# A change to a kernel

A Trainium2 kernel in raw Bass for eight cores. Each change is traced through the code before it is run; then its result is given, and at the end why.

## The inputs

From the reference program:

~~~python
D_MODEL = 1024
BATCH = 8
SEQ = 2048
DEPTH = 1
DEC_BATCH = 128
DEC_SEQ = 1
PAST_LEN = 16384
PAGE_SIZE = 128
EXPAND = 2
D_MIX = EXPAND * D_MODEL
D_POOL = D_MIX // 2
D_RET = D_MIX - D_POOL
POOL_WINDOWS = (2, 4, 8, 16)
N_POOL_GROUPS = len(POOL_WINDOWS)
POOL_GROUP = D_POOL // N_POOL_GROUPS
POOL_BUF = max(POOL_WINDOWS) - 1
N_HEADS = 8
HEAD_DIM = D_RET // N_HEADS
D_IN_PROJ = 2 * D_POOL + 4 * D_RET
N_META = 16
CHUNK = 128
ROPE_BASE = 10000.0
EPS = 1e-6
kernel_name = "hymba_pool_retention_step"
def setup_inputs(seed: int = 0) -> dict:
    key = jax.random.key(seed)
    ks = jax.random.split(key, 12)
    f32 = jnp.float32
    nrm = jax.random.normal
    return {
        "x_prompt": nrm(ks[0], (BATCH, SEQ, D_MODEL), f32),
        "x_sample": nrm(ks[1], (DEC_BATCH, DEC_SEQ, D_MODEL), f32),
        "state_ret": nrm(ks[2], (DEPTH, DEC_BATCH, N_HEADS, HEAD_DIM, HEAD_DIM), f32),
        "state_pool": nrm(ks[3], (DEPTH, DEC_BATCH, POOL_BUF, D_POOL), f32),
        "meta_tokens": nrm(ks[4], (N_META, D_MODEL), f32),
        "norm_w": 1.0 + 0.1 * nrm(ks[5], (DEPTH, D_MODEL), f32),
        "w_in": nrm(ks[6], (DEPTH, D_MODEL, D_IN_PROJ), f32) * D_MODEL ** -0.5,
        "w_pool": nrm(ks[7], (DEPTH, N_POOL_GROUPS, POOL_GROUP, POOL_GROUP), f32) * POOL_GROUP ** -0.5,
        "pool_scale": 1.0 + 0.1 * nrm(ks[8], (DEPTH, D_POOL), f32),
        "ret_norm_w": 1.0 + 0.1 * nrm(ks[9], (DEPTH, D_RET), f32),
        "w_out": nrm(ks[10], (DEPTH, D_MIX, D_MODEL), f32) * D_MIX ** -0.5,
        "final_norm_w": 1.0 + 0.1 * nrm(ks[11], (D_MODEL,), f32),
    }
~~~

## The kernel

This version passes the check below. Parts that the changes do not touch are left out, as marked.

~~~python
from contextlib import ExitStack
import numpy as np
import concourse.bass as bass
import concourse.mybir as mybir
from concourse.bass_utils import run_bass_kernel_spmd
F32 = mybir.dt.float32
BF16 = mybir.dt.bfloat16
ALU = mybir.AluOpType
AF = mybir.ActivationFunctionType
D = 1024
NH = 8
HD = 128
SEQ = 2048
NMETA = 16
NS = 16
PAST = 16384
EPS = 1e-6
NT = SEQ // 128
ENGS = ["pe", "act", "dve", "pool", "sp"]
WINS = (2, 4, 8, 16)
GAM = [1.0 - 2.0 ** (-5.0 - h) for h in range(NH)]
class Bank:
    def __init__(self):
        self.i = None
        self.users = []
class Task:
    def __init__(self, eng, fn, reads, writes, sem, cost, size, bias):
        self.eng, self.fn, self.reads, self.writes = eng, fn, list(reads), list(writes)
        self.sem, self.cost, self.size, self.bias = sem, cost, size, bias
        self.pre, self.suc = set(), set()
        self.queue, self.qsuc = None, []
class Prog:
    def __init__(self, nc):
        self.nc = nc
        self.tasks = []
        self.streams = {e: [] for e in ENGS}
        self.cnt = {}
        self.waited = {e: {} for e in ENGS}
        self.last_w = {}
        self.readers = {}
        self.stack = ExitStack()
        self.sems = {}
        self.heads = {}
    def sb(self, name, shape, dt):
        return self.stack.enter_context(self.nc.sbuf_tensor(name, list(shape), dt))
    def ps(self, name, shape, dt):
        return self.stack.enter_context(self.nc.psum_tensor(name, list(shape), dt))
    def op(self, eng, fn, reads=(), writes=(), sem=None, cost=0.2, size=0, bias=0.0, queue=None):
        t = Task(eng, fn, reads, writes, sem, cost, size, bias)
        if queue is not None:
            t.queue = self.heads.get(queue)
            self.heads[queue] = t
        self.tasks.append(t)
        return t
# ... lines 55 to 80 left out
    def lag(self, p, t):
        if p.size:
            return 2.0 + p.size / HBM
        if p.eng == "pe":
            return 0.06 if t.eng == "pe" else 0.25
        return 0.07
    def outside(self, b):
        first = b.users[0]
        last = max(u.i for u in b.users)
# ... lines 90 to 102 left out
    def schedule(self):
# ... lines 104 to 138 left out
        while len(done) < len(tasks):
            pick = None
            for e in ENGS:
# ... lines 142 to 157 left out
                s, t = max((c for c in cand if c[0] <= lo + SLACK[e]), key=lambda c: (c[1].rank, -c[1].i))
                if pick is None or s < pick[0]:
                    pick = (s, t)
            s, t = pick
            if t.takes is not None:
                t.takes.i = bank_at(t)[1]
                owner[t.takes.i] = t.takes
            ready[t.eng].discard(t)
            t.start = s
            free[t.eng] = s + t.cost
            t.end = s + t.cost
            if t.size:
                q = t.eng
                o = "pool" if q == "sp" else "sp"
                at = max(t.end, wire[q])
                both = max(0.0, min(wire[o] - at, 2 * t.size / HBM))
                wire[q] = at + t.size / HBM + both / 2
                if q == "sp":
                    wire[o] += both / 2
                t.end = wire[q] + 1.9
            done.add(t)
            order.append(t)
            for n in t.qsuc:
# ... lines 181 to 197 left out
    def place(self, t):
        def name(b):
            return "b%d" % b.i if isinstance(b, Bank) else b
        eng, sem = t.eng, t.sem
# ... lines 202 to 204 left out
        deps = {}
        def add(ev):
            if ev is not None and deps.get(ev[0], 0) < ev[1]:
                deps[ev[0]] = ev[1]
# ... lines 209 to 214 left out
        if eng == "pool" and sem is None:
            add(("pool", self.cnt.get("pool", 0)))
        w = self.waited[eng]
        for k, v in deps.items():
            if w.get(k, 0) < v:
                self.streams[eng].append(("wait", k, v))
                w[k] = v
        newv = self.cnt.get(semkey, 0) + inc
        self.cnt[semkey] = newv
        self.streams[eng].append(("ins", t.fn, semkey, inc))
        ev = (semkey, newv)
# ... lines 226 to 230 left out
    def finish(self):
        for k, v in self.cnt.items():
            if self.waited["sp"].get(k, 0) < v:
                self.streams["sp"].append(("wait", k, v))
                self.waited["sp"][k] = v
    def emit(self):
        nc = self.nc
        for k in self.cnt:
            self.sems[k] = self.stack.enter_context(nc.semaphore("s_" + k))
        block = self.stack.enter_context(nc.Block())
        def run(e, name):
            for item in self.streams[name]:
                if item[0] == "wait":
                    e.wait_ge(self.sems[item[1]], item[2])
                else:
                    _, fn, semkey, inc = item
                    fn(e).then_inc(self.sems[semkey], inc)
        @block.tensor
        def _(e):
            run(e, "pe")
        @block.scalar
        def _(e):
            run(e, "act")
        @block.vector
        def _(e):
            run(e, "dve")
        @block.gpsimd
        def _(e):
            run(e, "pool")
        @block.sync
        def _(e):
            run(e, "sp")
HBM = 320e3
MARGIN = 0.4
SLACK = {"pe": 0.15, "act": 0.1, "dve": 0.1, "pool": 0.05, "sp": 0.05}
def c_pe(n, cols):
    return n * (max(cols / 2400.0, 0.025) + 0.0025)
def c_act(n, cols, ptr=0, acc=0):
    c = 0.186 + cols * 0.000833 + 0.093 * ptr + 0.21 * acc
    return c + (n - 1) * (c - 0.105)
def c_dve(n, cols, rate=1.0, ptr=0):
    c = 0.150 + cols / (960.0 * rate) + 0.06 * ptr
    return c + (n - 1) * (c - 0.075)
class Buf:
    def __init__(self, ap, k):
        self.ap = ap
        self.k = list(k)
TX = 4
NG = 4
WORD = (10, 11, 6, 7, 8, 9, 4, 5, 2, 3, 0, 1)
def build_program():
    nc = bass.Bass("TRN2", target_bir_lowering=False)
    def din(name, shape):
        return nc.dram_tensor(name, list(shape), F32, kind="ExternalInput").ap()
    def dout(name, shape):
        return nc.dram_tensor(name, list(shape), F32, kind="ExternalOutput").ap()
# ... lines 287 to 291 left out
    w_in = din("w_in", [12, 128, 8 * 512])
    w_pool = din("w_pool", [4, 256, 256])
    pool_scale = din("pool_scale", [1, D])
# ... lines 295 to 300 left out
    ys = dout("ys", [NS, D])
# ... lines 302 to 305 left out
    P = Prog(nc)
    TM = 48
    w_in_bf = P.sb("w_in_bf", [128, 12, 8, 512], BF16)
    w_out_bf = P.sb("w_out_bf", [128, 16, D], BF16)
    w_pool_bf = P.sb("w_pool_bf", [128, 2048], BF16)
    pack = P.sb("pack", [128, 496], F32)
    normw = pack[:, 0:8]
    retwc = pack[:, 8:16]
    dec = pack[:, 16:48]
    ident = pack[:, 48:112].bitcast(BF16)
    mask = pack[:, 112:176].bitcast(BF16)
    band = pack[:, 176:496].bitcast(BF16)
    finw_b = P.sb("finw_b", [128, D], F32)
# ... lines 319 to 327 left out
    hnT_t = P.sb("hnTs", [128, 2 * D], BF16)
# ... lines 329 to 337 left out
    yT_t = P.sb("yT", [128, 2 * D], BF16)
    S_f32 = P.sb("S_f32", [128, D], F32)
    S_bf = P.sb("S_bf", [128, D], BF16)
    scr = P.sb("scr", [128, 4 * D], BF16)
# ... lines 342 to 347 left out
    Qm = P.sb("Qm", [128, 256], BF16)
    ss_x = P.sb("ss_x", [128, 4], F32)
    rs_x = P.sb("rs_x", [128, 4], F32)
    ss_r = P.sb("ss_r", [128, 8], F32)
    rs_r = P.sb("rs_r", [128, 8], F32)
    ss_f = P.sb("ss_f", [128, 3], F32)
    rs_f = P.sb("rs_f", [128, 1], F32)
    ss_s = P.sb("ss_s", [128, 1], F32)
    rs_s = P.sb("rs_s", [128, 1], F32)
    pp = P.ps("pp", [128, 4096], F32)
    ppb = pp[:].bitcast(BF16)
    def bk(b):
        return pp[:, b.i * 512:(b.i + 1) * 512]
    def bkb(b):
        return ppb[:, b.i * 1024:(b.i + 1) * 1024]
    def wo(i):
        return Buf(w_out_bf[:, i, :], ["wo%d" % i, "wo%db" % i])
    def wof(i):
        return Buf(w_out_bf[:, i, :].bitcast(F32), ["wo%d" % i, "wo%db" % i])
    def wof2(i):
        return Buf(w_out_bf[:, i:i + 2, :].rearrange("p a b -> p (a b)").bitcast(F32),
                   ["wo%d" % i, "wo%db" % i, "wo%d" % (i + 1), "wo%db" % (i + 1)])
    def sck(a, n):
        return ["sc%d%s" % (i, z) for i in range(a, a + n) for z in ("", "h")]
    def sc(a, n):
        return Buf(scr[:, a * 512:(a + n) * 512], sck(a, n))
    def scy(a):
        return Buf(scr[:, a * 512:(a + 4) * 512], sck(a, 4))
    def scf(a, n):
        return Buf(scr[:, a * 512:(a + n) * 512].bitcast(F32), sck(a, n))
    xA = Buf(xA_t[:, :], ["xA", "xAs", "xAm", "xAh"])
# ... lines 379 to 384 left out
    def nextF():
        fs = Fsets[Fmode[0]]
        fr[0] += 1
        return fs[fr[0] % len(fs)]
    WOK = ["wo%d%s" % (i, z) for i in range(16) for z in ("", "b")]
    yTk = ["yT%d" % i for i in range(8)]
    hnb = Buf(hn_t[:, :], ["hn"])
    ryb = Buf(ry_t[:, :], ["ryA", "ryB"])
    hnT = {0: Buf(xrb[:, 1024:1024 + 8 * TM], ["xr2"]), 3: Buf(xrb[:, 0:1024], ["xr0", "xr1"]),
           1: Buf(hnT_t[:, 0:D], ["hnT0"]), 2: Buf(hnT_t[:, D:2 * D], ["hnT1"])}
    hnT[4] = Buf(F0_t[:, 512:1024].bitcast(BF16), ["f0b"])
    for t in range(5, NT + 1):
        hnT[t] = Buf(hnT_t[:, (t % 2) * D:(t % 2 + 1) * D], ["hnT%d" % (t % 2)])
    uB = {0: Buf(uM_t[:, :], ["uMA", "uMB"])}
    plB = {}
    for t in range(1, NT + 1):
        uB[t] = Buf(u_t[:, (t % 2) * D:(t % 2 + 1) * D], ["u%dA" % (t % 2), "u%dB" % (t % 2)])
        plB[t] = wo(15) if t <= 3 else Buf(pl_t[:, :], ["W0A", "W0B"])
# ... lines 403 to 405 left out
    GB = {}
# ... lines 407 to 421 left out
    Sinb = [scf(2 * i, 2) for i in range(3)]
    Sbf = sc(6, 1)
    Rh = sc(7, 1)
    uniq = [0]
    def dma(eng, out, in_, reads, writes, nbytes, sem=None, bias=0.0, queue=None):
        if sem is None:
            uniq[0] += 1
            sem = "d_u%d" % uniq[0]
        return P.op(eng, lambda e: e.dma_start(out=out, in_=in_), reads=reads, writes=writes, sem=sem,
                    cost=0.9 if eng == "pool" else 0.5, size=nbytes, bias=bias, queue=queue)
    def tT(t):
        return 128 if t else TM
    def wk(blk):
        return ["win%d" % blk, "win%dd" % blk, "win%da" % blk]
    def load_w(blk):
        dma("pool", w_in_bf[:, blk, :, :].rearrange("p a b -> p (a b)"), w_in[blk], [], wk(blk), 1 << 21, queue="w")
    def load_w_out(b):
        dma("pool", w_out_bf[:, b * 4:(b + 1) * 4, :].rearrange("p a b -> p (a b)"), w_out[b], [], ["wo%d%s" % (i, z) for i in range(4 * b, 4 * b + 4) for z in ("", "b")], 1 << 21, queue="w")
    def fold_w(blk):
        for eng, k0 in (("dve", 0), ("act", 4)):
            def f(e, eng=eng, k0=k0):
                r = None
                for kc in range(k0, k0 + 4):
                    w = w_in_bf[:, blk, kc, :]
                    s = normw[:, kc:kc + 1]
                    if eng == "act":
                        r = e.activation(out=w, in_=w, func=AF.Copy, scale=s)
                    else:
                        r = e.tensor_scalar(out=w, in0=w, scalar1=s, scalar2=None, op0=ALU.mult)
                return r
            P.op(eng, f, reads=["normw", "win%d" % blk], writes=["win%d%s" % (blk, eng[0])],
                 cost=1.1 if eng == "dve" else c_act(4, 512, ptr=1))
    def fold_w_out():
        for a in (8, 12):
            def f(e, a=a):
                r = None
                for kc in range(a, a + 4):
                    w = w_out_bf[:, kc, :]
                    r = e.tensor_scalar(out=w, in0=w, scalar1=retwc[:, kc - 8:kc - 7], scalar2=None, op0=ALU.mult)
                return r
            P.op("dve", f, reads=["retwc"] + WOK[2 * a:2 * a + 8], writes=WOK[2 * a:2 * a + 8], cost=c_dve(4, D, 4))
    def rstd(ss, rs, c0, n, r0, r1, inv_n, ssk, rsk, i0=None):
        i0 = r0 if i0 is None else i0
        P.op("dve", lambda e: e.tensor_scalar(out=rs[r0:r1, c0:c0 + n], in0=ss[i0:i0 + r1 - r0, c0:c0 + n], scalar1=inv_n,
                                              scalar2=EPS, op0=ALU.mult, op1=ALU.add), reads=[ssk], writes=[rsk],
             cost=0.17)
        P.op("pool", lambda e: e.tensor_tensor(out=rs[r0:r1, c0:c0 + n], in0=rs[r0:r1, c0:c0 + n],
                                               in1=nh[r0:r1, 0:n], op=ALU.pow), reads=[rsk, "nh"], writes=[rsk],
             cost=0.45 + 0.13 * n)
    def load_x(t, dst, queue=None):
        dma("pool" if queue else "sp", dst.ap, x[(t - 1) * 128:t * 128, :], [], dst.k, 1 << 19,
            None if queue or dst is not xA else "d_xA", queue=queue)
    def load_cs(t, queue=None):
        T = tT(t)
        dma("pool" if queue else "sp", csB[t].ap[:T, :], c_cs[t, 0:T, :], [], csB[t].k, 1 << 16,
            None if queue else "d_cs%d" % (t % 4), queue=queue)
    def A1(t, xb, hb):
        T = tT(t)
        c = t % 4
        P.op("act", lambda e: e.activation(out=hb.ap[:T, :], in_=xb.ap[:T, :], func=AF.Square,
                                           accum_out=ss_x[:T, c:c + 1]), reads=xb.k, writes=hb.k + ["ss_x%d" % c],
             cost=c_act(1, D, acc=1))
        rstd(ss_x, rs_x, c, 1, 0, T, 1.0 / D, "ss_x%d" % c, "rs_x%d" % c)
        P.op("dve", lambda e: e.tensor_scalar(out=hb.ap[:T, :], in0=xb.ap[:T, :], scalar1=rs_x[:T, c:c + 1],
                                              scalar2=None, op0=ALU.mult), reads=xb.k + ["rs_x%d" % c], writes=hb.k,
             cost=0.76)
    def tr_mm(T, src):
        b = Bank()
        def tr(e):
            r = None
            for c in range(8):
                r = e.transpose(out=bkb(b)[:, c * T:(c + 1) * T], in_=src.ap[:T, c * 128:(c + 1) * 128],
                                identity=ident[:T, :T])
            return r
        P.op("pe", tr, reads=src.k + ["ident"], writes=[b], cost=c_pe(8, T))
        return b
    def dtr(src, dst, dk, sem):
        P.op("sp", lambda e: e.dma_start_transpose(out=dst.rearrange("p (c t) -> p c t", c=8), in_=src.ap),
             reads=src.k, writes=dk, sem=sem, cost=0.6, size=1 << 19)
    def A2(t, hb):
        T = tT(t)
        d = hnT[t]
        if t > NG:
            dtr(hb, d.ap, d.k, "d_th%d" % (t % 2))
            return
        b = tr_mm(T, hb)
        def ev(e):
            r = None
            for kc in range(8):
                r = e.tensor_scalar(out=d.ap[:, kc * T:(kc + 1) * T], in0=bkb(b)[:, kc * T:(kc + 1) * T],
                                    scalar1=normw[:, kc:kc + 1], scalar2=None, op0=ALU.mult)
            return r
        P.op("dve", ev, reads=[b, "normw"], writes=d.k, cost=c_dve(8, T))
    def pj_mm(t, c0):
        T = tT(t)
        h = hnT[t]
        b = Bank()
        def mm(e):
            r = None
            for kc in range(8):
                r = e.matmul(bk(b)[:T, :], lhsT=h.ap[:, kc * T:(kc + 1) * T],
                             rhs=w_in_bf[:, c0 // 512, kc, :], start=(kc == 0), stop=(kc == 7))
            return r
        P.op("pe", mm, reads=h.k + wk(c0 // 512), writes=[b], cost=c_pe(8, 512))
        return b
    def gp_mm(t, fcs):
        T = tT(t)
        h = hnT[t]
        b = Bank()
        def mm(e):
            r = None
            for i, fc in enumerate(fcs):
                for kc in range(8):
                    r = e.matmul(bk(b)[:, i * T:(i + 1) * T], lhsT=w_in_bf[:, 2 + fc // 4, kc, fc % 4 * 128:(fc % 4 + 1) * 128],
                                 rhs=h.ap[:, kc * T:(kc + 1) * T], start=(kc == 0), stop=(kc == 7))
            return r
        P.op("pe", mm, reads=h.k + wk(2 + fcs[0] // 4), writes=[b], cost=c_pe(32, T))
        return b
    def act_ev(dst, dk, src, sk, n, func=AF.Copy):
        P.op("act", lambda e: e.activation(out=dst() if callable(dst) else dst, in_=src(), func=func),
             reads=sk, writes=dk, cost=c_act(1, n))
    def rotary(t, which, hh):
        T = tT(t)
        b = pj_mm(t, (2 if which == "q" else 3) * D + hh * 512)
        Fa, Fb = nextF()
        dslot = (0 if t else 2) if which == "q" else (1 if t else 3)
        def ev(e):
            r = None
            for i in range(4):
                h = 4 * hh + i
                r = e.activation(out=Fa.ap[:T, i * 128:(i + 1) * 128], in_=bk(b)[:T, i * 128:(i + 1) * 128],
                                 func=AF.Copy, scale=dec[:T, dslot * 8 + h:dslot * 8 + h + 1])
            return r
# ... lines 555 to 562 left out
        def rot(e):
            e.scalar_tensor_tensor(out=f1[:, :, 0, :], in0=f0[:, :, 1, :], scalar=-1.0, in1=sinb,
                                   op0=ALU.mult, op1=ALU.mult)
            return e.tensor_tensor(out=f1[:, :, 1, :], in0=f0[:, :, 0, :], in1=sinb, op=ALU.mult)
# ... lines 567 to 571 left out
    def p_u(t):
        T = tT(t)
        for hh in range(2):
            b = pj_mm(t, hh * 512)
            sl = slice(hh * 512, (hh + 1) * 512)
            if t in (0, NT):
                R = NS if t == 0 else 128
# ... lines 579 to 585 left out
    def p_gp(t):
        T = tT(t)
        for hh in range(2):
            b = gp_mm(t, range(4 * hh, 4 * hh + 4))
            if t:
                act_ev(sgB[t].ap[:, hh * 512:(hh + 1) * 512], [sgB[t].k[hh]], lambda b=b: bk(b), [b], 512, AF.Silu)
            else:
                act_ev(sgps[:, hh * 64:(hh + 1) * 64].rearrange("p (f s) -> p f s", f=4), ["sgps"],
                       lambda b=b: bk(b)[:, 0:4 * T].rearrange("p (f s) -> p f s", f=4)[:, :, 0:NS], [b], 64, AF.Silu)
    def p_v(t):
        T = tT(t)
        for hh in range(2):
            b = pj_mm(t, 4 * D + hh * 512)
            act_ev(vB[t].ap[:T, hh * 512:(hh + 1) * 512], [vB[t].k[hh]], lambda b=b: bk(b)[:T, :], [b], 512)
    def p_gr(t):
        for hh in range(2):
            b = pj_mm(t, 5 * D + hh * 512)
            sl = slice(hh * 512, (hh + 1) * 512)
            if t:
                act_ev(GB[t].ap[:, sl], [GB[t].k[hh]], lambda b=b: bk(b), [b], 512, AF.Silu)
            else:
                act_ev(vM_t[64:64 + NS, sl], ["Gs"], lambda b=b: bk(b)[0:NS, :], [b], 512, AF.Silu)
    qTb = Buf(qT_t[:, :], ["qT"])
    kTb = Buf(kT_t[:, :], ["kT"])
    W0k = ["W0A", "W0B"]
    def tr_to(t, src, dst, sem):
        if t >= TX:
            dtr(src, dst.ap, dst.k, sem)
            return
        b = tr_mm(128, src)
        act_ev(dst.ap, dst.k, lambda: bkb(b), [b], D)
    def att_dS(t):
        kb, vb = kdB[t], vB[t]
        r0, r1 = (0, 128) if t else (32, 32 + NMETA)
        out = []
        for g in range(2):
            b = Bank()
            def mm(e, b=b, g=g):
                r = None
                for i in range(4):
                    h = 4 * g + i
                    r = e.matmul(bk(b)[:, i * 128:(i + 1) * 128], lhsT=kb.ap[r0:r1, h * 128:(h + 1) * 128],
                                 rhs=vb.ap[r0:r1, h * 128:(h + 1) * 128], start=True, stop=True)
                return r
# ... lines 630 to 632 left out
    def att(t):
        tr_to(t, qdb, qTb, "d_tq")
        tr_to(t, kdB[t], kTb, "d_tk")
        for g, tag in ((0, "A"), (1, "B")):
            b = Bank()
            def mm(e, b=b, g=g):
                r = None
                for i in range(4):
                    h = 4 * g + i
                    r = e.matmul(bk(b)[:, i * 128:(i + 1) * 128], lhsT=kTb.ap[:, h * 128:(h + 1) * 128],
                                 rhs=qTb.ap[:, h * 128:(h + 1) * 128], start=True, stop=True)
                return r
            P.op("pe", mm, reads=qTb.k + kTb.k, writes=[b], cost=c_pe(4, 128))
            def ev(e, b=b, g=g):
                r = None
                for i in range(4):
                    h = 4 * g + i
                    r = e.scalar_tensor_tensor(out=W0[:, h * 128:(h + 1) * 128], in0=bk(b)[:, i * 128:(i + 1) * 128],
                                               scalar=float(GAM[h] ** -128.0), in1=mask[:, :],
                                               op0=ALU.mult, op1=ALU.mult)
                return r
# ... lines 654 to 656 left out
        for g, tag in ((0, "A"), (1, "B")):
            b = Bank()
            def mm(e, b=b, g=g):
                r = None
                for i in range(4):
                    h = 4 * g + i
                    o = bk(b)[:, i * 128:(i + 1) * 128]
                    e.matmul(o, lhsT=W0[:, h * 128:(h + 1) * 128], rhs=vb.ap[:, h * 128:(h + 1) * 128],
                             start=True, stop=False)
                    r = e.matmul(o, lhsT=qTb.ap[:, h * 128:(h + 1) * 128], rhs=S_bf[:, h * 128:(h + 1) * 128],
                                 start=False, stop=True)
                return r
# ... lines 669 to 672 left out
            def upd(e, b=b, g=g):
                r = None
                for i in range(4):
                    h = 4 * g + i
                    r = e.scalar_tensor_tensor(out=S_f32[:, h * 128:(h + 1) * 128], in0=S_f32[:, h * 128:(h + 1) * 128],
                                               scalar=float(GAM[h] ** 128.0), in1=bk(b)[:, i * 128:(i + 1) * 128],
                                               op0=ALU.mult, op1=ALU.add)
                return r
# ... lines 681 to 685 left out
            def sq(e, b=b, g=g):
                r = None
                for i in range(4):
                    h = 4 * g + i
                    r = e.activation(out=ry_t[:, h * 128:(h + 1) * 128], in_=bk(b)[:, i * 128:(i + 1) * 128],
                                     func=AF.Square, accum_out=ss_r[:, h:h + 1])
                return r
            P.op("act", sq, reads=[b], writes=["ry" + tag, "ss_r" + tag], cost=c_act(4, 128, acc=1))
            rstd(ss_r, rs_r, 4 * g, 4, 0, 128, 1.0 / HD, "ss_r" + tag, "rs_r" + tag)
            def gate(e, b=b, g=g):
                r = None
                for i in range(4):
                    h = 4 * g + i
                    r = e.scalar_tensor_tensor(out=ry_t[:, h * 128:(h + 1) * 128], in0=bk(b)[:, i * 128:(i + 1) * 128],
                                               scalar=rs_r[:, h:h + 1], in1=gb.ap[:, h * 128:(h + 1) * 128],
                                               op0=ALU.mult, op1=ALU.mult)
                return r
# ... lines 703 to 712 left out
    def s_copy(g):
        tag = "AB"[g]
        P.op("dve", lambda e: e.tensor_copy(out=S_bf[:, g * 512:(g + 1) * 512], in_=S_f32[:, g * 512:(g + 1) * 512]),
             reads=["S_f32" + tag], writes=["S_bf" + tag], cost=c_dve(1, 512, 2))
    def pool(t):
        ucur, upr = uB[t], uB[t - 1]
        po = 576 if t == 1 else 512
        yb, sg, pl = yTB[t], sgB[t], plB[t]
        for hh in range(2):
            b = Bank()
            def mm(e, b=b, hh=hh):
                r = None
                for jj in range(4):
                    j = 4 * hh + jj
                    g = j // 2
                    e.matmul(bk(b)[:, jj * 128:(jj + 1) * 128], lhsT=ucur.ap[:, j * 128:(j + 1) * 128],
                             rhs=band[:, g * 128:(g + 1) * 128], start=True, stop=False)
                    r = e.matmul(bk(b)[:, jj * 128:jj * 128 + 16], lhsT=upr.ap[:, j * 128:(j + 1) * 128],
                                 rhs=band[:, po + g * 16:po + (g + 1) * 16], start=False, stop=True)
                return r
# ... lines 733 to 737 left out
            def mm2(e, b=b, hh=hh):
                r = None
                for gg in range(2):
                    g = 2 * hh + gg
                    for dd in range(2):
                        o = (gg * 2 + dd) * 128
                        for cc in range(2):
                            wc = (g * 2 + cc) * 256 + dd * 128
                            r = e.matmul(bk(b)[:, o:o + 128], lhsT=w_pool_bf[:, wc:wc + 128],
                                         rhs=pl.ap[:, (2 * g + cc) * 128:(2 * g + cc + 1) * 128],
                                         start=(cc == 0), stop=(cc == 1))
                return r
# ... lines 750 to 753 left out
    def outp(t):
        T = 128 if t else NS
        yap, yk, st = (yTB[t].ap, yTB[t].k, 128) if t else (yTs, ["yTs"], 16)
        xb = xr if 0 < t < NT else xA if t else Buf(F0_t[:, :], ["f0a", "f0a", "f0b", "f0b"])
        xk = xb.k
        sem = "d_xr%d" % (t if t in (0, NT) else 1)
        if t:
            dma("sp", xb.ap, x[(t - 1) * 128:t * 128, :], [], xb.k, 1 << 19, sem)
        else:
            dma("sp", xb.ap[:T, :], xs[:, :], [], xb.k, 1 << 16, sem)
        fin = t == NT
        for nt in range(2):
            b = Bank()
            for half in range(2):
                def mm(e, b=b, nt=nt, half=half):
                    r = None
                    for kc in range(8 * half, 8 * half + 8):
                        r = e.matmul(bk(b)[:T, :], lhsT=yap[:, kc * st:kc * st + T],
                                     rhs=w_out_bf[:, kc, nt * 512:(nt + 1) * 512], start=(kc == 0), stop=(kc == 15))
                    return r
                P.op("pe", mm, reads=(yk[4 * half:4 * half + 4] if t else yk) + WOK[16 * half:16 * half + 16] + ([b] if half else xk[2 * nt:2 * nt + 2]),
                     writes=[b], cost=c_pe(8, 512))
            sl = slice(nt * 512, (nt + 1) * 512)
            hk = xk[2 * nt:2 * nt + 2]
            P.op("dve", lambda e, b=b, sl=sl: e.tensor_tensor(out=xb.ap[:T, sl], in0=xb.ap[:T, sl], in1=bk(b)[:T, :],
                                                              op=ALU.add), reads=hk + [b], writes=hk, cost=c_dve(1, 512))
            P.op("act", lambda e, b=b, nt=nt, sl=sl: e.activation(
                out=bk(b)[:T, :], in_=xb.ap[:T, sl], func=AF.Square, accum_out=ss_f[:T, nt:nt + 1]),
                reads=hk, writes=[b, "ss_f%d" % nt], cost=c_act(1, 512, acc=1))
            if not nt:
                P.op("dve", lambda e: e.tensor_scalar(
                    out=ss_f[:T, 2:3], in0=ss_f[:T, 0:1], scalar1=1.0 / D, scalar2=EPS, op0=ALU.mult, op1=ALU.add),
                    reads=["ss_f0"], writes=["ss_f2"], cost=0.17)
        P.op("dve", lambda e: e.scalar_tensor_tensor(
            out=rs_f[:T, :], in0=ss_f[:T, 1:2], scalar=1.0 / D, in1=ss_f[:T, 2:3], op0=ALU.mult, op1=ALU.add),
            reads=["ss_f1", "ss_f2"], writes=["rs_f"], cost=0.17)
        P.op("pool", lambda e: e.tensor_tensor(out=rs_f[:T, :], in0=rs_f[:T, :], in1=nh[:T, 0:1], op=ALU.pow),
             reads=["rs_f", "nh"], writes=["rs_f"], cost=0.58)
        w = 512 if fin else D
        for c0 in range(0, D, w):
            sl = slice(c0, c0 + w)
            kk = xk[c0 // 256:(c0 + w) // 256]
            P.op("dve", lambda e, sl=sl: e.scalar_tensor_tensor(out=xb.ap[:T, sl], in0=xb.ap[:T, sl], scalar=rs_f[:T, 0:1],
                                                                in1=finw_b[:T, sl], op0=ALU.mult, op1=ALU.mult),
                 reads=kk + ["rs_f", "finw_b"], writes=kk, cost=c_dve(1, w, ptr=1))
            dma("sp", y[(t - 1) * 128:t * 128, sl] if t else ys[:, :], xb.ap[:T, sl], kk, [],
                (w << 9) if t else (1 << 16), "d_y%d" % (c0 // 512 if fin else 2))
    def s_load(s):
        h, qd = s // 4, s % 4
        dma("sp", Sinb[s % 3].ap.rearrange("p (s v) -> p s v", s=4), S_in[h, :, 4 * qd:4 * qd + 4, :], [],
            Sinb[s % 3].k, 1 << 18, "d_sl%d" % (s % 3))
    GR = 64
    def s_head(h):
# ... lines 807 to 809 left out
        for qd in range(4):
# ... lines 811 to 826 left out
            act_ev(Sbf.ap, Sbf.k, lambda sb=sb: sb.ap, sb.k, 512)
            def mm(e, qd=qd):
                r = None
                for sl in range(4):
                    s_ = 4 * qd + sl
                    r = e.matmul(bk(bo)[0:NS, 0:128], lhsT=Qm[:, s_ * 16:(s_ + 1) * 16],
                                 rhs=Sbf.ap[:, sl * 128:(sl + 1) * 128], start=(s_ == 0), stop=(s_ == 15))
                return r
# ... lines 835 to 843 left out
    def s_retT():
        b = Bank()
        def tr(e):
            r = None
            for h in range(NH):
                r = e.transpose(out=bkb(b)[:, h * 16:(h + 1) * 16], in_=uM_t[GR:GR + NS, h * 128:(h + 1) * 128],
                                identity=ident[GR:GR + NS, GR:GR + NS])
            return r
        P.op("pe", tr, reads=["uM64", "ident"], writes=[b], cost=0.4)
        P.op("dve", lambda e: e.tensor_copy(out=yTs[:, 128:256], in_=bkb(b)[:, 0:128]),
             reads=[b], writes=["yTs"], cost=c_dve(1, 128))
# ... lines 855 to 863 left out
        def mm1(e):
            r = None
            for j in range(8):
                g = j // 2
                o = bk(b)[:, j * NS:(j + 1) * NS]
                e.matmul(o, lhsT=spb.ap[:120, j * 128:(j + 1) * 128], rhs=cselv[:120, 0, g, :], start=True, stop=False)
                e.matmul(o, lhsT=spb.ap[:120, 1024 + j * 128:1024 + (j + 1) * 128], rhs=cselv[:120, 1, g, :],
                         start=False, stop=False)
                r = e.matmul(o, lhsT=uM_t[0:NS, j * 128:(j + 1) * 128], rhs=cuv[:NS, g, :], start=False, stop=True)
            return r
# ... lines 874 to 876 left out
        b2 = Bank()
        def mm2(e):
            r = None
            for i2 in range(8):
                g, dd = i2 // 2, i2 % 2
                for cc in range(2):
                    o = (g * 2 + cc) * 256 + dd * 128
                    r = e.matmul(bk(b2)[:, i2 * NS:(i2 + 1) * NS], lhsT=w_pool_bf[:, o:o + 128],
                                 rhs=pls.ap[:, (2 * g + cc) * NS:(2 * g + cc + 1) * NS], start=(cc == 0), stop=(cc == 1))
            return r
# ... lines 887 to 893 left out
    P.op("dve", lambda e: e.memset(Qm[:, :], 0.0), writes=["Qm"], cost=0.4)
    P.op("act", lambda e: e.activation(out=ss_s[:, :], in_=nh[:, 0:1], func=AF.Square), reads=["nh"], writes=["ss_s"],
         cost=1.5, bias=1e5)
    load_x(1, stage[1])
    dma("sp", pack[:], c_pack[:, :], [], ["ident", "mask", "band", "dec", "normw", "retwc"], 1 << 18, queue="i")
    P.heads["i"] = P.tasks[-1]
    dma("sp", xA_t[0:NS, :], xs[:, :], [], ["xAs"], 1 << 16)
    dma("sp", xA_t[32:32 + NMETA, :], meta[:, :], [], ["xAm"], 1 << 16)
    hbufs = [hnb, ryb, qdb, Buf(W0[:, :], W0k), sgB[4]]
    order0 = (1, 0, 2, 3, 4)
    load_w(WORD[0])
    load_x(2, stage[2], "w")
    load_cs(1, "w")
    load_cs(0, "w")
    load_w(WORD[1])
    load_x(3, stage[3], "w")
    load_cs(2, "w")
    load_w(WORD[2])
    for i, t in enumerate(order0):
        if t == 4:
            load_x(4, xA, "w")
        A1(t, stage.get(t, xA), hbufs[i])
        A2(t, hbufs[i])
    load_cs(3, "w")
    load_w(WORD[3])
    load_cs(4, "w")
    for i in range(4, 10):
        load_w(WORD[i])
    load_x(5, xA, "w")
    load_w(WORD[10])
    load_w(WORD[11])
    dma("sp", scr[:, :].bitcast(F32).rearrange("p (g cc d) -> p g cc d", g=4, cc=2),
        w_pool.rearrange("g (cc p) d -> p g cc d", p=128), ["win0"], sc(0, 8).k, 1 << 20, queue="late")
    dma("sp", yT_t[:].bitcast(F32), pool_scale[0:1, :].broadcast_to([128, D]), ["win0"], yTk, 1 << 19, queue="late")
    dma("sp", finw_b[:], finw[0:1, :].broadcast_to([128, D]), ["win1"], ["finw_b"], 1 << 19, queue="late")
    P.op("dve", lambda e: e.tensor_tensor(
        out=w_pool_bf[:].rearrange("p (g cc d) -> p g cc d", g=4, cc=2),
        in0=scr[:, :].bitcast(F32).rearrange("p (g cc d) -> p g cc d", g=4, cc=2),
        in1=yT_t[:].bitcast(F32).rearrange("p (g d) -> p g d", g=4).unsqueeze(2).broadcast_to([128, 4, 2, 256]),
        op=ALU.mult), reads=sc(0, 8).k + yTk, writes=["w_pool_bf"], cost=2.3)
    for t in order0:
        p_gr(t)
    for t in order0:
        for hh in range(2):
            rotary(t, "k", hh)
# ... lines 939 to 953 left out
        reads=[bq], writes=["qTs"], cost=0.3)
# ... lines 955 to 973 left out
    for blk in WORD:
        fold_w(blk)
    fold_w_out()
    def head(t):
        load_cs(t)
        A1(t, xA, hnb)
        if t + 1 <= NT:
            load_x(t + 1, xA)
        A2(t, hnb)
    def proj(t):
        p_u(t)
        for hh in range(2):
            rotary(t, "q", hh)
        for hh in range(2):
            rotary(t, "k", hh)
        p_v(t)
        p_gr(t)
        p_gp(t)
# ... lines 992 to 1017 left out
    half = HD // 2
# ... lines 1019 to 1031 left out
    sc = HD ** -0.5
# ... lines 1033 to 1061 left out
    def bits(a):
        u = np.ascontiguousarray(a).view(np.uint32) >> 16
        return (u[:, 0::2] | (u[:, 1::2] << 16)).astype(np.uint32).view(np.float32)
# ... lines 1065 to 1067 left out
_CACHE = {}
def kernel(x_prompt, x_sample, state_ret, state_pool, meta_tokens, norm_w, w_in, w_pool,
# ... lines 1070 to 1097 left out
    R = res.results
# ... lines 1099 to 1106 left out
~~~

## The check

Each version is built for the chip and then run in the instruction-level simulator with its race detector on. The run must end, and the outputs must be finite and agree with the reference within bounds. A version can fail by a data race, a semaphore race, a deadlock, NaN or inf, wrong values, a read of memory that it has not written, or a refusal by the build. The simulator fills memory that was never written with NaN and refuses most reads of bytes that still belong to an earlier tile.

## Change 1, to the kernel above

~~~diff
--- before.py
+++ after.py
@@ -167,7 +167,7 @@
             free[t.eng] = s + t.cost
             t.end = s + t.cost
             if t.size:
-                q = t.eng
+                q = "pool" if t.eng == "pool" else "sp"
                 o = "pool" if q == "sp" else "sp"
                 at = max(t.end, wire[q])
                 both = max(0.0, min(wire[o] - at, 2 * t.size / HBM))
@@ -350,7 +350,7 @@
     rs_x = P.sb("rs_x", [128, 4], F32)
     ss_r = P.sb("ss_r", [128, 8], F32)
     rs_r = P.sb("rs_r", [128, 8], F32)
-    ss_f = P.sb("ss_f", [128, 3], F32)
+    ss_f = P.sb("ss_f", [128, 4], F32)
     rs_f = P.sb("rs_f", [128, 1], F32)
     ss_s = P.sb("ss_s", [128, 1], F32)
     rs_s = P.sb("rs_s", [128, 1], F32)
@@ -391,10 +391,10 @@
     hnb = Buf(hn_t[:, :], ["hn"])
     ryb = Buf(ry_t[:, :], ["ryA", "ryB"])
     hnT = {0: Buf(xrb[:, 1024:1024 + 8 * TM], ["xr2"]), 3: Buf(xrb[:, 0:1024], ["xr0", "xr1"]),
-           1: Buf(hnT_t[:, 0:D], ["hnT0"]), 2: Buf(hnT_t[:, D:2 * D], ["hnT1"])}
+           1: Buf(hnT_t[:, 0:D], ["hnT0", "hnT0a"]), 2: Buf(hnT_t[:, D:2 * D], ["hnT1"])}
     hnT[4] = Buf(F0_t[:, 512:1024].bitcast(BF16), ["f0b"])
     for t in range(5, NT + 1):
-        hnT[t] = Buf(hnT_t[:, (t % 2) * D:(t % 2 + 1) * D], ["hnT%d" % (t % 2)])
+        hnT[t] = Buf(hnT_t[:, (t % 2) * D:(t % 2 + 1) * D], [["hnT0", "hnT0a"], ["hnT1"]][t % 2])
     uB = {0: Buf(uM_t[:, :], ["uMA", "uMB"])}
     plB = {}
     for t in range(1, NT + 1):
@@ -431,10 +431,13 @@
                     cost=0.9 if eng == "pool" else 0.5, size=nbytes, bias=bias, queue=queue)
     def tT(t):
         return 128 if t else TM
-    def wk(blk):
-        return ["win%d" % blk, "win%dd" % blk, "win%da" % blk]
-    def load_w(blk):
-        dma("pool", w_in_bf[:, blk, :, :].rearrange("p a b -> p (a b)"), w_in[blk], [], wk(blk), 1 << 21, queue="w")
+    def wk(blk, half=None):
+        a, b = ["win%d" % blk, "win%dd" % blk], ["win%de" % blk, "win%da" % blk]
+        return a + b if half is None else b if half else a
+    def load_w(blk, half=None):
+        k0, k1 = (0, 8) if half is None else (4 * half, 4 * half + 4)
+        dma("pool", w_in_bf[:, blk, k0:k1, :].rearrange("p a b -> p (a b)"), w_in[blk, :, k0 * 512:k1 * 512], [],
+            wk(blk, half), (k1 - k0) << 18, queue="w")
     def load_w_out(b):
         dma("pool", w_out_bf[:, b * 4:(b + 1) * 4, :].rearrange("p a b -> p (a b)"), w_out[b], [], ["wo%d%s" % (i, z) for i in range(4 * b, 4 * b + 4) for z in ("", "b")], 1 << 21, queue="w")
     def fold_w(blk):
@@ -449,7 +452,7 @@
                     else:
                         r = e.tensor_scalar(out=w, in0=w, scalar1=s, scalar2=None, op0=ALU.mult)
                 return r
-            P.op(eng, f, reads=["normw", "win%d" % blk], writes=["win%d%s" % (blk, eng[0])],
+            P.op(eng, f, reads=["normw", "win%d%s" % (blk, "e" if k0 else "")], writes=["win%d%s" % (blk, eng[0])],
                  cost=1.1 if eng == "dve" else c_act(4, 512, ptr=1))
     def fold_w_out():
         for a in (8, 12):
@@ -460,10 +463,10 @@
                     r = e.tensor_scalar(out=w, in0=w, scalar1=retwc[:, kc - 8:kc - 7], scalar2=None, op0=ALU.mult)
                 return r
             P.op("dve", f, reads=["retwc"] + WOK[2 * a:2 * a + 8], writes=WOK[2 * a:2 * a + 8], cost=c_dve(4, D, 4))
-    def rstd(ss, rs, c0, n, r0, r1, inv_n, ssk, rsk, i0=None):
+    def rstd(ss, rs, c0, n, r0, r1, inv_n, ssk, rsk, i0=None, behind=()):
         i0 = r0 if i0 is None else i0
         P.op("dve", lambda e: e.tensor_scalar(out=rs[r0:r1, c0:c0 + n], in0=ss[i0:i0 + r1 - r0, c0:c0 + n], scalar1=inv_n,
-                                              scalar2=EPS, op0=ALU.mult, op1=ALU.add), reads=[ssk], writes=[rsk],
+                                              scalar2=EPS, op0=ALU.mult, op1=ALU.add), reads=[ssk] + list(behind), writes=[rsk],
              cost=0.17)
         P.op("pool", lambda e: e.tensor_tensor(out=rs[r0:r1, c0:c0 + n], in0=rs[r0:r1, c0:c0 + n],
                                                in1=nh[r0:r1, 0:n], op=ALU.pow), reads=[rsk, "nh"], writes=[rsk],
@@ -481,7 +484,7 @@
         P.op("act", lambda e: e.activation(out=hb.ap[:T, :], in_=xb.ap[:T, :], func=AF.Square,
                                            accum_out=ss_x[:T, c:c + 1]), reads=xb.k, writes=hb.k + ["ss_x%d" % c],
              cost=c_act(1, D, acc=1))
-        rstd(ss_x, rs_x, c, 1, 0, T, 1.0 / D, "ss_x%d" % c, "rs_x%d" % c)
+        rstd(ss_x, rs_x, c, 1, 0, T, 1.0 / D, "ss_x%d" % c, "rs_x%d" % c, None, () if t else hnT[1].k[:1])
         P.op("dve", lambda e: e.tensor_scalar(out=hb.ap[:T, :], in0=xb.ap[:T, :], scalar1=rs_x[:T, c:c + 1],
                                               scalar2=None, op0=ALU.mult), reads=xb.k + ["rs_x%d" % c], writes=hb.k,
              cost=0.76)
@@ -505,24 +508,36 @@
             dtr(hb, d.ap, d.k, "d_th%d" % (t % 2))
             return
         b = tr_mm(T, hb)
+        n = 5 if t == 1 else 8
         def ev(e):
             r = None
-            for kc in range(8):
+            for kc in range(n):
                 r = e.tensor_scalar(out=d.ap[:, kc * T:(kc + 1) * T], in0=bkb(b)[:, kc * T:(kc + 1) * T],
                                     scalar1=normw[:, kc:kc + 1], scalar2=None, op0=ALU.mult)
             return r
-        P.op("dve", ev, reads=[b, "normw"], writes=d.k, cost=c_dve(8, T))
+        P.op("dve", ev, reads=[b, "normw"], writes=d.k[:1] if n < 8 else d.k, cost=c_dve(n, T))
+        if n < 8:
+            def ev2(e):
+                r = None
+                for kc in range(n, 8):
+                    r = e.activation(out=d.ap[:, kc * T:(kc + 1) * T], in_=bkb(b)[:, kc * T:(kc + 1) * T],
+                                     func=AF.Copy, scale=normw[:, kc:kc + 1])
+                return r
+            P.op("act", ev2, reads=[b, "normw"], writes=d.k[1:], cost=c_act(8 - n, T, ptr=1))
     def pj_mm(t, c0):
         T = tT(t)
         h = hnT[t]
         b = Bank()
-        def mm(e):
-            r = None
-            for kc in range(8):
-                r = e.matmul(bk(b)[:T, :], lhsT=h.ap[:, kc * T:(kc + 1) * T],
-                             rhs=w_in_bf[:, c0 // 512, kc, :], start=(kc == 0), stop=(kc == 7))
-            return r
-        P.op("pe", mm, reads=h.k + wk(c0 // 512), writes=[b], cost=c_pe(8, 512))
+        blk = c0 // 512
+        for half in ((0, 1) if blk == WORD[0] and t <= NG else (None,)):
+            def mm(e, half=half):
+                r = None
+                for kc in range(4 * (half or 0), 4 if half == 0 else 8):
+                    r = e.matmul(bk(b)[:T, :], lhsT=h.ap[:, kc * T:(kc + 1) * T],
+                                 rhs=w_in_bf[:, blk, kc, :], start=(kc == 0), stop=(kc == 7))
+                return r
+            P.op("pe", mm, reads=h.k + wk(blk, half) + ([b] if half else []), writes=[b],
+                 cost=c_pe(8 if half is None else 4, 512))
         return b
     def gp_mm(t, fcs):
         T = tT(t)
@@ -762,42 +777,56 @@
         else:
             dma("sp", xb.ap[:T, :], xs[:, :], [], xb.k, 1 << 16, sem)
         fin = t == NT
-        for nt in range(2):
+        chunks = [(0, 512), (512, 256), (768, 256)] if fin else [(0, 512), (512, 512)]
+        z = scf(0, 4)
+        for n, (c0, w) in enumerate(chunks):
+            last = n + 1 == len(chunks)
+            sl = slice(c0, c0 + w)
+            hk = xk[c0 // 256:(c0 + w) // 256]
             b = Bank()
             for half in range(2):
-                def mm(e, b=b, nt=nt, half=half):
+                def mm(e, b=b, sl=sl, w=w, half=half):
                     r = None
                     for kc in range(8 * half, 8 * half + 8):
-                        r = e.matmul(bk(b)[:T, :], lhsT=yap[:, kc * st:kc * st + T],
-                                     rhs=w_out_bf[:, kc, nt * 512:(nt + 1) * 512], start=(kc == 0), stop=(kc == 15))
+                        r = e.matmul(bk(b)[:T, 0:w], lhsT=yap[:, kc * st:kc * st + T],
+                                     rhs=w_out_bf[:, kc, sl], start=(kc == 0), stop=(kc == 15))
                     return r
-                P.op("pe", mm, reads=(yk[4 * half:4 * half + 4] if t else yk) + WOK[16 * half:16 * half + 16] + ([b] if half else xk[2 * nt:2 * nt + 2]),
-                     writes=[b], cost=c_pe(8, 512))
-            sl = slice(nt * 512, (nt + 1) * 512)
-            hk = xk[2 * nt:2 * nt + 2]
-            P.op("dve", lambda e, b=b, sl=sl: e.tensor_tensor(out=xb.ap[:T, sl], in0=xb.ap[:T, sl], in1=bk(b)[:T, :],
-                                                              op=ALU.add), reads=hk + [b], writes=hk, cost=c_dve(1, 512))
-            P.op("act", lambda e, b=b, nt=nt, sl=sl: e.activation(
-                out=bk(b)[:T, :], in_=xb.ap[:T, sl], func=AF.Square, accum_out=ss_f[:T, nt:nt + 1]),
-                reads=hk, writes=[b, "ss_f%d" % nt], cost=c_act(1, 512, acc=1))
-            if not nt:
+                P.op("pe", mm, reads=(yk[4 * half:4 * half + 4] if t else yk) + WOK[16 * half:16 * half + 16] + ([b] if half else hk),
+                     writes=[b], cost=c_pe(8, w))
+            P.op("dve", lambda e, b=b, sl=sl, w=w: e.tensor_tensor(out=xb.ap[:T, sl], in0=xb.ap[:T, sl], in1=bk(b)[:T, 0:w],
+                                                                  op=ALU.add), reads=hk + [b], writes=hk, cost=c_dve(1, w))
+            P.op("act", lambda e, b=b, n=n, sl=sl, w=w: e.activation(
+                out=bk(b)[:T, 0:w], in_=xb.ap[:T, sl], func=AF.Square, accum_out=ss_f[:T, n:n + 1]),
+                reads=hk, writes=[b, "ss_f%d" % n], cost=c_act(1, w, acc=1))
+            if fin:
+                P.op("dve", lambda e, sl=sl: e.tensor_tensor(out=z.ap[:, sl], in0=xb.ap[:, sl], in1=finw_b[:, sl],
+                                                             op=ALU.mult),
+                     reads=hk + ["finw_b"] + (["rs_f"] if last else []), writes=z.k[4 * (c0 // 512):4 * (c0 // 512) + 4], cost=c_dve(1, w))
+            if n:
+                P.op("dve", lambda e, n=n, last=last: e.scalar_tensor_tensor(
+                    out=rs_f[:T, :] if last else ss_f[:T, 3:4], in0=ss_f[:T, n:n + 1], scalar=1.0 / D, in1=ss_f[:T, 3:4],
+                    op0=ALU.mult, op1=ALU.add), reads=["ss_f%d" % n, "ss_f3"], writes=["rs_f"] if last else ["ss_f3"],
+                    cost=0.17)
+            else:
                 P.op("dve", lambda e: e.tensor_scalar(
-                    out=ss_f[:T, 2:3], in0=ss_f[:T, 0:1], scalar1=1.0 / D, scalar2=EPS, op0=ALU.mult, op1=ALU.add),
-                    reads=["ss_f0"], writes=["ss_f2"], cost=0.17)
-        P.op("dve", lambda e: e.scalar_tensor_tensor(
-            out=rs_f[:T, :], in0=ss_f[:T, 1:2], scalar=1.0 / D, in1=ss_f[:T, 2:3], op0=ALU.mult, op1=ALU.add),
-            reads=["ss_f1", "ss_f2"], writes=["rs_f"], cost=0.17)
+                    out=ss_f[:T, 3:4], in0=ss_f[:T, 0:1], scalar1=1.0 / D, scalar2=EPS, op0=ALU.mult, op1=ALU.add),
+                    reads=["ss_f0"], writes=["ss_f3"], cost=0.17)
         P.op("pool", lambda e: e.tensor_tensor(out=rs_f[:T, :], in0=rs_f[:T, :], in1=nh[:T, 0:1], op=ALU.pow),
              reads=["rs_f", "nh"], writes=["rs_f"], cost=0.58)
-        w = 512 if fin else D
-        for c0 in range(0, D, w):
-            sl = slice(c0, c0 + w)
-            kk = xk[c0 // 256:(c0 + w) // 256]
-            P.op("dve", lambda e, sl=sl: e.scalar_tensor_tensor(out=xb.ap[:T, sl], in0=xb.ap[:T, sl], scalar=rs_f[:T, 0:1],
-                                                                in1=finw_b[:T, sl], op0=ALU.mult, op1=ALU.mult),
-                 reads=kk + ["rs_f", "finw_b"], writes=kk, cost=c_dve(1, w, ptr=1))
-            dma("sp", y[(t - 1) * 128:t * 128, sl] if t else ys[:, :], xb.ap[:T, sl], kk, [],
-                (w << 9) if t else (1 << 16), "d_y%d" % (c0 // 512 if fin else 2))
+        if not fin:
+            P.op("dve", lambda e: e.scalar_tensor_tensor(out=xb.ap[:T, :], in0=xb.ap[:T, :], scalar=rs_f[:T, 0:1],
+                                                         in1=finw_b[:T, :], op0=ALU.mult, op1=ALU.mult),
+                 reads=xk + ["rs_f", "finw_b"], writes=xk, cost=c_dve(1, D, ptr=1))
+            dma("sp", y[(t - 1) * 128:t * 128, :] if t else ys[:, :], xb.ap[:T, :], xk, [], (1 << 19) if t else (1 << 16),
+                "d_y2")
+            return
+        P.op("dve", lambda e: e.tensor_scalar(out=z.ap[:, 0:512], in0=z.ap[:, 0:512], scalar1=rs_f[:, 0:1], scalar2=None,
+                                              op0=ALU.mult), reads=z.k[0:4] + ["rs_f"], writes=z.k[0:4], cost=0.5)
+        P.op("act", lambda e: e.activation(out=z.ap[:, 512:1024], in_=z.ap[:, 512:1024], func=AF.Copy, scale=rs_f[:, 0:1]),
+             reads=z.k[4:8] + ["rs_f"], writes=z.k[4:8], cost=c_act(1, 512, ptr=1))
+        for i, eng in enumerate(("sp", "act")):
+            sl = slice(512 * i, 512 * i + 512)
+            dma(eng, y[(NT - 1) * 128:, sl], z.ap[:, sl], z.k[4 * i:4 * i + 4], [], 1 << 18, "d_y%d" % i)
     def s_load(s):
         h, qd = s // 4, s % 4
         dma("sp", Sinb[s % 3].ap.rearrange("p (s v) -> p s v", s=4), S_in[h, :, 4 * qd:4 * qd + 4, :], [],
@@ -900,9 +929,10 @@
     dma("sp", xA_t[0:NS, :], xs[:, :], [], ["xAs"], 1 << 16)
     dma("sp", xA_t[32:32 + NMETA, :], meta[:, :], [], ["xAm"], 1 << 16)
     hbufs = [hnb, ryb, qdb, Buf(W0[:, :], W0k), sgB[4]]
-    order0 = (1, 0, 2, 3, 4)
-    load_w(WORD[0])
+    order0 = (1, 2, 0, 3, 4)
     load_x(2, stage[2], "w")
+    load_w(WORD[0], 0)
+    load_w(WORD[0], 1)
     load_cs(1, "w")
     load_cs(0, "w")
     load_w(WORD[1])
@@ -919,12 +949,13 @@
     load_cs(4, "w")
     for i in range(4, 10):
         load_w(WORD[i])
+        if i == 5:
+            dma("pool", yT_t[:].bitcast(F32), pool_scale[0:1, :].broadcast_to([128, D]), [], yTk, 1 << 19, queue="w")
+            dma("pool", scr[:, :].bitcast(F32).rearrange("p (g cc d) -> p g cc d", g=4, cc=2),
+                w_pool.rearrange("g (cc p) d -> p g cc d", p=128), [], sc(0, 8).k, 1 << 20, queue="w")
     load_x(5, xA, "w")
     load_w(WORD[10])
     load_w(WORD[11])
-    dma("sp", scr[:, :].bitcast(F32).rearrange("p (g cc d) -> p g cc d", g=4, cc=2),
-        w_pool.rearrange("g (cc p) d -> p g cc d", p=128), ["win0"], sc(0, 8).k, 1 << 20, queue="late")
-    dma("sp", yT_t[:].bitcast(F32), pool_scale[0:1, :].broadcast_to([128, D]), ["win0"], yTk, 1 << 19, queue="late")
     dma("sp", finw_b[:], finw[0:1, :].broadcast_to([128, D]), ["win1"], ["finw_b"], 1 << 19, queue="late")
     P.op("dve", lambda e: e.tensor_tensor(
         out=w_pool_bf[:].rearrange("p (g cc d) -> p g cc d", g=4, cc=2),
~~~

### Trace

1. The hunks in order.
- `schedule`: `q` maps any non-pool issuer to the "sp" wire, for the new ACT-issued DMA.
- `ss_f` grows from 3 to 4 columns.
- `hnT[1]` and even t≥6 get the keys `hnT0`, `hnT0a`.
- `wk`/`load_w` gain `half`, with a new key `win%de` for kc 4..7.
- `fold_w`: the ACT half reads `win%de`.
- `rstd` gains `behind`.
- `A1`: for t=0 it passes `hnT[1].k[:1]`.
- `A2`: for t=1, DVE evacuates kc 0..4 and ACT kc 5..7 of one bank `b`.
- `pj_mm`: block 10 with t≤4 is split into two PE ops on one bank.
- `outp`: chunks, a running sum in `ss_f[:,3]`, scratch `z = scf(0, 4)`, a store from ACT.
- Prologue: `order0` changes, block 10 loads in halves, and the `pool_scale` and `w_pool` loads move to queue "w".

2. `schedule`. The ACT DMA has `size` 1<<18, so `wire[q]` is indexed. With `q` = "sp" the key is the one SP DMAs already use. This alters only the time estimate.

3. Keys of `hnT`. Tile 1 uses `hnT_t[:, 0:D]` with keys `hnT0`, `hnT0a`. For t=6, 8, …, 16 the slice is again `0:D` with both keys. For t=5, 7, … it is `D:2*D` with `hnT1`, as for tile 2. `dtr` for t=6 writes `d.k`, both keys, so it follows the DVE write, the ACT write and every matmul that read `h.k`. Bytes and keys agree.

4. Weight halves. `load_w(10, 0)` moves `w_in[10, :, 0:2048]` into `w_in_bf[:, 10, 0:4, :]` under `win10`, `win10d`. Half 1 moves columns 2048:4096 into kc 4:8 under `win10e`, `win10a`. Each DMA takes a fresh `d_u` semaphore. The fp32 to bf16 cast stays on the pool queue, where the Trainium skill, DMA: Bandwidth & Descriptors, places casting DMAs. In `fold_w`, DVE (k0=0) reads `win10` and writes `win10d`. ACT (k0=4) reads `win10e` and writes `win10a`. Earlier matmuls read the `d` and `a` keys, so each fold follows the readers of its half. Whole-block loads write all four keys, so `win%de` has a writer for every block.

5. `pj_mm` split. With half=0 the range is `range(0, 4)`, `start` at kc 0. With half=1 it is `range(4, 8)`, `stop` at kc 7, and the op reads and writes `b`. With None it is `range(0, 8)`. Can another group clear the written-bits between the halves? `b` is a whole bank owned by this `Bank`, and both ops are its users. `outp` builds its groups with the same `([b] if half else ...)` read, which chains the second half to the first. The sum is complete.

6. `behind`. In the new order (1, 2, 0, 3, 4), `A2(1)` writes `hnT0` before `A1(0)` is traced. The extra read is an ordering edge to an existing writer and forms no cycle. The buffers shift: tile 2 takes `ryb`, tile 0 takes `qdb`. `tr_mm(T, hb)` reads `src.ap[:T]`, the 48 rows that `A1` wrote. Each `hb` is written under `hb.k` before it is read.

7. `A2` for t=1, T=128, n=5. PE writes `bkb(b)[:, 0:1024]` with `writes=[b]`; that is 1024 bf16, one 2 KiB bank, on all 128 partitions. The two evacuations are:
`P.op("dve", ev, reads=[b, "normw"], writes=d.k[:1] ...)`, reading bf16 columns 0:640, and
`P.op("act", ev2, reads=[b, "normw"], writes=d.k[1:], ...)`, reading columns 640:1024.
Does anything order them? Both name `b` only as a read. Their writes are the disjoint keys `hnT0` and `hnT0a`, and `normw` is read by both. On the printed lists each depends on the PE transposes and neither on the other. The Trainium skill, PSUM — Partial Sum Buffer, states that two different engines on one bank and quadrant collide, a ScalarE read against a VectorE read included, even on disjoint columns. Both engines cover all four quadrants here. The lines of `graph` and `place` that turn a read of a `Bank` into an edge or a wait are left out. The printed part keeps `last_w` and `readers`, the tables for read-after-write and write-after-read edges, and no printed line chains two readers. In the printed passing code, where two engines share a bank, one names it as a write (`outp`) or a data key chains them (`sq`, `rstd`, `gate`). This new pair has neither. By the printed lines the two reads of the bank are unordered.

8. `outp` for t<NT. The chunks are (0,512) and (512,512). At n=0, `ss_f[:,3]` = `ss_f[:,0]`/D + EPS under `ss_f3`. At n=1, last, `rs_f` = `ss_f[:,1]`/D + `ss_f[:,3]`. The final multiply and the store on `d_y2` cover the full width with `xk`. The arithmetic equals the old one.

9. `outp` for t=16. `xk` = `xA`, `xAs`, `xAm`, `xAh`, and `hk` is `xk[0:2]`, `xk[2:3]`, `xk[3:4]`. Each chunk takes its own bank with 512, 256 and 256 columns. DVE reads `b`, then ACT reads `hk` and writes `b`, so the pair is chained. The sum runs n=0 into `ss_f3`, n=1 in place, n=2 into `rs_f`; columns 0..2 hold the squares and column 3 the running value. `z` is `scr[:, 0:2048]` as 1024 fp32 with 8 keys. fp32 columns 0:512 lie in `sc0`, `sc1`, which is `z.k[0:4]`; columns 512:1024 are `z.k[4:8]`, written by n=1 and n=2. Does the `rs_f` read at the last chunk use a stale value? It is an ordering key only; the instruction reads `xb` and `finw_b`. It is traced before the `rs_f` write, which then follows it. The scalings read `rs_f` after the pool `pow`. The result x·`finw_b`·rs is the old product reordered.

10. Final stores. SP stores columns 0:512 on `d_y0`, ACT stores 512:1024 on `d_y1`, one DMA per semaphore. ACT may issue a plain DMA. Its read of `z.k[4:8]` depends on the scaling activation; the wait comes from lines of `place` that are left out. `finish` waits on every count.

11. Moved loads. `yT_t` and `scr` are now written from the pool queue under `yTk` and `sc(0, 8).k`, without the `win0` read. The multiply into `w_pool_bf` is traced later and reads the same keys. The printed prologue shows no earlier use of either buffer under other names. The `w_pool` pattern has 8 runs of 1 KiB per partition, 1024 runs in all, which is modest.

12. Weighing. Steps 2 to 6 and 8 to 11 close on their keys and indices, and no build refusal is visible. The open finding is step 7: DVE and ACT read one PSUM bank with no shared written key, both released by the same PE event. It occurs at the first tile, ahead of everything in `outp`, and stands unless an unprinted line serialises the readers of a bank or a wait made for another key orders the two. The forecast is a PSUM bank conflict reported as a data race.

Verdict before the run: it fails with a data race (chance of passing: 42 in 100).

### Result

The version failed with a data race.

~~~text
PsumBankConflict: PSUM bank conflict (core 0): DVE READ(pp) and the earlier Activation READ(pp) both use PSUM bank 0, partitions 0-31, and nothing orders them: the earlier instruction is Activation instruction #5 and engine DVE is only synchronized with Activation instructions through #3.
Prior Instruction I-5268 : ACT Activation out=[dt.bfloat16@hnTs_set+640:[[2048, 128], [1, 128]]] in=[dt.bfloat16@pp_set+640:[[8192, 128], [1, 128]], 0, dt.float32@pack_set+5:[[496, 128], [1, 1]], 0] func=ActivationFunctionType.Copy 
Current Instruction I-6528 : DVE TensorScalarPtr out=[dt.bfloat16@hnTs_set:[[2048, 128], [1, 128]]] in=[dt.bfloat16@pp_set:[[8192, 128], [1, 128]], dt.float32@pack_set:[[496, 128], [1, 1]]] op0=AluOpType.mult reverse0=False op1=AluOpType.bypass reverse1=False apply_transpose=False is_tensor_scalar_addr=False is_scalar_tensor_tensor=False is_tensor_tensor_scan=False negate_second_output=False 
~~~

## Trying a fix

Step 7 found this: ACT I-5268 reads `pp` from bf16 column 640 with `pack` column 5, DVE I-6528 from column 0 with `pack` column 0, both in bank 0; DVE is synchronized with ACT only through #3, not #5. Separate banks cure it and keep both evacuations concurrent.

~~~diff
--- before.py
+++ after.py
@@ -489,13 +489,13 @@
                                               scalar2=None, op0=ALU.mult), reads=xb.k + ["rs_x%d" % c], writes=hb.k,
              cost=0.76)
-    def tr_mm(T, src):
+    def tr_mm(T, src, c0=0, c1=8):
         b = Bank()
         def tr(e):
             r = None
-            for c in range(8):
+            for c in range(c0, c1):
                 r = e.transpose(out=bkb(b)[:, c * T:(c + 1) * T], in_=src.ap[:T, c * 128:(c + 1) * 128],
                                 identity=ident[:T, :T])
             return r
-        P.op("pe", tr, reads=src.k + ["ident"], writes=[b], cost=c_pe(8, T))
+        P.op("pe", tr, reads=src.k + ["ident"], writes=[b], cost=c_pe(c1 - c0, T))
         return b
     def dtr(src, dst, dk, sem):
@@ -508,6 +508,6 @@
             dtr(hb, d.ap, d.k, "d_th%d" % (t % 2))
             return
-        b = tr_mm(T, hb)
         n = 5 if t == 1 else 8
+        b = tr_mm(T, hb, 0, n)
         def ev(e):
             r = None
@@ -518,11 +518,12 @@
         P.op("dve", ev, reads=[b, "normw"], writes=d.k[:1] if n < 8 else d.k, cost=c_dve(n, T))
         if n < 8:
+            b2 = tr_mm(T, hb, n, 8)
             def ev2(e):
                 r = None
                 for kc in range(n, 8):
-                    r = e.activation(out=d.ap[:, kc * T:(kc + 1) * T], in_=bkb(b)[:, kc * T:(kc + 1) * T],
+                    r = e.activation(out=d.ap[:, kc * T:(kc + 1) * T], in_=bkb(b2)[:, kc * T:(kc + 1) * T],
                                      func=AF.Copy, scale=normw[:, kc:kc + 1])
                 return r
-            P.op("act", ev2, reads=[b, "normw"], writes=d.k[1:], cost=c_act(8 - n, T, ptr=1))
+            P.op("act", ev2, reads=[b2, "normw"], writes=d.k[1:], cost=c_act(8 - n, T, ptr=1))
     def pj_mm(t, c0):
         T = tT(t)
~~~

Five transposes fill `b` and three fill `b2`, at unchanged columns, so each bank has one reading engine, and reuse of a bank waits for its reader. The new risk is one more bank held at tile 1 and a different schedule. The early stop may also have hidden a fault in `outp`: whether `z` overlaps the last tile's `yTB`, and whether the ACT store waits for the scaling, rest on lines left out. The bank cure itself is sound, so a pass is likely. Chance of passing: 79 in 100.

The patched version passed the check.

The run confirms that the conflict is gone and that no further fault shows in the check; the patched version was not run on a chip. The patch cures the fault: `b` and `b2` each have one reading engine, and no edge is added between the two evacuations. It gives up one more bank and a second PE task at tile 1. The forecast's two doubts about `outp` rested on left-out lines; the check reported neither.

## Why change 1 failed

The deciding rule comes from the Trainium skill, PSUM — Partial Sum Buffer: two engines on one bank and quadrant at once collide, reads against reads and disjoint columns included. Before the change DVE alone evacuated this bank in `A2`, so no second reader needed an order.

A chip would be harmed where the reads overlap in time: that page reports error 1004 and mostly wrong data for colliding readers (not run here).

The trace in hindsight. Step 7 decided it, and its account holds. It rested partly on left-out lines that turn a read of a `Bank` into an edge or a wait; the message settles that doubt for this pair, since it reports that nothing orders the two reads. Steps 10 and 11 also leaned on left-out lines (the wait before the ACT-issued store, earlier users of `scr` and `yT_t`). The patch leaves those parts alone, so the patched version has them and the simulator accepts them; their behaviour on a chip is not run.

To carry over. When a change splits the evacuation of a PSUM bank between VectorE and ScalarE, check that each engine reads its own bank, or its own 32-partition quadrants of a shared bank, or that a wait orders the two; disjoint columns and disjoint output keys do not separate two readers of one bank and quadrant.
